# A change to a kernel

A Trainium2 kernel in Tile for eight cores. Each change is traced through the code before it is run; then its result is given, and at the end why.

## The inputs

From the reference program:

~~~python
D_MODEL = 2048
BATCH = 1
SEQ = 256
DEPTH = 1
MIX_WIDTH = D_MODEL
FOURIER_WIDTH = MIX_WIDTH // 2
N_FOURIER_GROUPS = 4
FOURIER_GROUP_DIM = FOURIER_WIDTH // N_FOURIER_GROUPS
ATTN_WIDTH = MIX_WIDTH - FOURIER_WIDTH
HEAD_DIM = 128
N_HEADS = ATTN_WIDTH // HEAD_DIM
WINDOW_DILATIONS = ((128, 1), (512, 4), (2048, 16))
D_FF = 4 * D_MODEL
IN_WIDTH = FOURIER_WIDTH + 3 * ATTN_WIDTH
RMS_EPS = 1e-6
kernel_name = "hybrid_fourier_dilated_alibi_block"
_drawn_inputs = setup_float32
def setup_float32(seed: int = 0) -> dict:
    key = jax.random.key(0)
    ks = jax.random.split(key, 10)
    f32 = jnp.float32
    x = jax.random.normal(ks[0], (BATCH, SEQ, D_MODEL), f32)
    norm_mix_g = 1.0 + 0.02 * jax.random.normal(ks[1], (DEPTH, D_MODEL), f32)
    w_in = jax.random.normal(ks[2], (DEPTH, D_MODEL, IN_WIDTH), f32) * D_MODEL ** -0.5
    w_fourier = jax.random.normal(ks[3], (DEPTH, N_FOURIER_GROUPS, FOURIER_GROUP_DIM, FOURIER_GROUP_DIM), f32) * FOURIER_GROUP_DIM ** -0.5
    w_out = jax.random.normal(ks[4], (DEPTH, MIX_WIDTH, D_MODEL), f32) * MIX_WIDTH ** -0.5
    norm_mlp_g = 1.0 + 0.02 * jax.random.normal(ks[5], (DEPTH, D_MODEL), f32)
    w_up = jax.random.normal(ks[6], (DEPTH, D_MODEL, D_FF), f32) * D_MODEL ** -0.5
    w_down = jax.random.normal(ks[7], (DEPTH, D_FF, D_MODEL), f32) * D_FF ** -0.5
    norm_final_g = 1.0 + 0.02 * jax.random.normal(ks[8], (D_MODEL,), f32)
    return {"x": x, "norm_mix_g": norm_mix_g, "w_in": w_in, "w_fourier": w_fourier,
            "w_out": w_out, "norm_mlp_g": norm_mlp_g, "w_up": w_up, "w_down": w_down,
            "norm_final_g": norm_final_g}
def setup_float32(seed=0):
    import zlib
    import numpy as np
    out = dict(_drawn_inputs(seed))
    spreads = {}
    factors = {'norm_mix_g': 4.899, 'norm_mlp_g': 3.251, 'norm_final_g': 2.863}
    for name, (base, spread) in spreads.items():
        noise = np.random.default_rng([zlib.crc32(name.encode()), seed]).standard_normal(out[name].shape)
        drawn = base * np.exp(spread * noise) if base else spread * noise
        out[name] = __import__('jax').numpy.asarray(drawn.astype(out[name].dtype))
    for name, factor in factors.items():
        out[name] = (out[name] * factor).astype(out[name].dtype)
    return out
def setup_inputs():
    return {k: jnp.asarray(v).astype(jnp.bfloat16) for k, v in setup_float32(0).items()}
~~~

## The kernel

This version passes the check below.

~~~python
import math
import ml_dtypes
import numpy as np
import concourse.bass as bass
from concourse import mybir
from concourse.libnrt import logical_to_physical_core_id, PhysicalAddress
from concourse.replica_groups import get_dma_mask_from_physical
F32 = mybir.dt.float32
BF16 = mybir.dt.bfloat16
ALU = mybir.AluOpType
ACTF = mybir.ActivationFunctionType
AX = mybir.AxisListType
ENG = mybir.EngineType
EPS = 1e-6
SEQ = 256
ACT_SET = 6
GROUPS = [list(range(8))]
def input_shard_spec():
    c8 = ("core_a", "core_b", "hbm")
    cols = ("hbm", "core_a", "core_b")
    return {
        "x": (None, None, "hbm"),
        "norm_mix_g": (None, "hbm"),
        "w_in": (None, "hbm", None),
        "w_fourier": (None, ("core_a", "core_b"), None, "hbm"),
        "w_out": (None, None, cols),
        "norm_mlp_g": (None, cols),
        "w_up": (None, None, c8),
        "w_down": (None, c8, None),
    }
def _tables():
    s = np.arange(SEQ)
    ang = 2.0 * np.pi * ((s[:, None] * s[None, :]) % SEQ) / SEQ
    cs = np.stack([np.cos(ang) / 16.0, np.sin(ang) / 16.0], axis=1)
    cs = cs.reshape(2, 128, 2, SEQ).transpose(1, 0, 2, 3)
    dist = np.abs(s[:, None] - s[None, :])
    count = (dist <= 64).astype(np.float64) + (dist % 4 == 0) + (dist % 16 == 0)
    bias = np.empty((8, 128, 2, SEQ))
    for h in range(8):
        b = np.where(count > 0, -(2.0 ** -(h + 1)) * dist, -1e30)
        bias[h] = b.reshape(2, 128, SEQ).transpose(1, 0, 2)
    count = count.reshape(2, 128, SEQ).transpose(1, 0, 2)
    bf = ml_dtypes.bfloat16
    return (
        np.ascontiguousarray(cs).astype(bf),
        np.ascontiguousarray(bias).astype(bf),
        np.ascontiguousarray(count).astype(bf),
    )
def kernel(tc, ins, outs):
    nc = tc.nc
    with (
        tc.sbuf_pool(name="sb", bufs=1) as sb,
        tc.psum_pool(name="ps", bufs=1) as ps,
    ):
        _body(tc, nc, ins, outs[0], sb, ps)
def _body(tc, nc, ins, out, sb, ps):
    pe, act, dve, pool, sp = nc.tensor, nc.scalar, nc.vector, nc.gpsimd, nc.sync
    def T(shape, name, dtype=BF16):
        return sb.tile(shape, dtype, name=name)
    def P(bank, shape, dtype=F32):
        return ps.tile(shape, dtype, name=f"p{bank}", tag=f"bank{bank}")
    def after(dma, *insts):
        for i in insts:
            tc.add_manual_dep(
                dma.ins,
                i.ins.name,
                mybir.DependencyInfo(mybir.DependencyClass.Sync, mybir.DependencyReason.DATA),
                reason="load pacing",
            )
        return dma
    cs_d, bias_d, cnt_d = (
        nc.inline_tensor(t, name=n) for t, n in zip(_tables(), ("cs_tab", "bias_tab", "cnt_tab"))
    )
    x = T([128, 2, 1024], "x")
    xT = T([128, 8, SEQ], "xT")
    grow = T([32, 128], "grow")
    gT = T([128, 10], "gT", F32)
    ident = T([128, 128], "ident")
    ident32 = T([128, 128], "ident32", F32)
    ones = T([128, 128], "ones")
    ones32 = T([128, 128], "ones32", F32)
    wq, wk, wu_, wv = (T([128, 8, 256], n) for n in ("wq", "wk", "wu_", "wv"))
    bias = T([128, 2, SEQ], "bias")
    cnt = T([128, 2, SEQ], "cnt")
    cs = T([128, 2, 2, SEQ], "cs")
    wf = T([128, 2, 128], "wf")
    wo = T([128, 16, 256], "wo")
    wup = T([128, 2, 4, 2, 1024], "wup")
    wdn = T([128, 4, 8, 512], "wdn")
    g3 = T([64, 512], "g3")
    ssp = T([128, 2], "ssp", F32)
    ssall = T([128, 8, 2], "ssall", F32)
    r_q = T([128, SEQ], "r_q", F32)
    r_k = T([128, SEQ], "r_k", F32)
    r_u = T([128, 2, SEQ], "r_u")
    r_v = T([128, 2, 128], "r_v")
    yf_all = T([128, 8, SEQ], "yf_all")
    ya_all = T([128, 8, SEQ], "ya_all")
    hg_all = [T([128, 8, SEQ], f"hg_all{i}") for i in range(2)]
    ss2_all = T([128, 8, 2], "ss2_all", F32)
    hres = T([128, 2, SEQ], "hres")
    rs = [[T([128, 512], f"rs{t}{c}") for c in range(4)] for t in range(2)]
    fin = [[T([64, 8, 256], f"fin{t}{h}") for h in range(2)] for t in range(2)]
    shared = [ssall, r_q, r_k, r_u, r_v, yf_all, ya_all, *hg_all, ss2_all, hres]
    shared += [*rs[0], *rs[1], *fin[0], *fin[1]]
    S = dict(
        (n, i)
        for i, n in enumerate(
            ["ss", "q", "k", "u", "v", "yf", "ya", "h0", "h1", "ss2", "hres"]
            + [f"rs{t}{c}" for t in range(2) for c in range(4)]
            + [f"f{t}{h}" for t in range(2) for h in range(2)]
        )
    )
    with (
        tc.manual_schedule(),
        tc.collective(replica_groups=GROUPS, shared_outs=[t[:] for t in shared], sems=len(S)) as cc,
    ):
        def gather(name, dst, src, pattern="R p f -> S p R f", **kw):
            inc = cc.remote_dma_broadcast_einops(
                dst, src, remote_sem=cc.sems[S[name]], repeat=pattern, **kw
            )
            cc.wait_inc(cc.sems[S[name]], inc, acquire=[dst])
        def a2a(name, dst, src, pattern):
            inc = cc.remote_dma_broadcast_einops(
                dst, src, remote_sem=cc.sems[S[name]], rearrange=pattern
            )
            cc.wait_inc(cc.sems[S[name]], inc, acquire=[dst])
        chain = []
        def ld(out_, in_, *gates, depth=2):
            i = sp.dma_start(out=out_, in_=in_)
            g = list(gates)
            if depth and len(chain) >= depth:
                g.append(chain[-depth])
            after(i, *g)
            chain.append(i)
            return i
        act.add_instruction(
            mybir.InstLoadActFuncSet(act_func_set_id=ACT_SET, name=nc.get_next_instruction_name())
        )
        xv = ins["x"][0].rearrange("(t p) d -> p t d", p=128)
        for t in range(2):
            act.dma_start(out=x[:, t, :], in_=xv[:, t, :])
        act.dma_start(out=grow[0:8, :], in_=ins["norm_mix_g"].rearrange("o (k p) -> (o k) p", p=128))
        act.dma_start(out=grow[8:10, :], in_=ins["norm_mlp_g"].rearrange("o (k p) -> (o k) p", p=128))
        pid_s = sp.partition_id()
        pair_s = sp.snap(pid_s // 2)
        wi = ins["w_in"][0].rearrange("(k p) c -> p k c", p=128)
        def load_w(tile, base, *gates, depth=2):
            return ld(tile[:], wi[:, :, bass.ds(pair_s * 256 + base, 256)], *gates, depth=depth)
        load_w(wq, 1024)
        load_w(wk, 2048)
        warm = T([128, 512], "warm")
        dve.memset(warm[:], 0.0)
        def fill(bank, n, cols=512):
            p = P(bank, [128, 512])
            for _ in range(n):
                pe.matmul(p[:, 0:cols], lhsT=warm[:, 0:128], rhs=warm[:, 0:cols], start=True, stop=True)
        fill(7, 5)
        dve.memset(ones32[:], 1.0)
        dve.memset(ones[:], 1.0)
        epst = T([128, 1], "epst", F32)
        dve.memset(epst[:], EPS)
        pool.affine_select(
            out=ident32[:], in_=ones32[:], pattern=[[-1, 128]], compare_op=ALU.is_equal,
            fill=0.0, base=0, channel_multiplier=1,
        )
        dve.tensor_copy(ident[:], ident32[:])
        pid_v = dve.partition_id()
        par_v = dve.snap(pid_v % 2)
        oth_v = dve.snap((pid_v + 1) % 2)
        quart_v = dve.snap(pid_v // 2)
        def inv_sqrt(dst, ssum):
            n = dst.shape[0]
            act.activation(dst[:], ssum[:], ACTF.Ln, scale=1.0 / 2048.0, bias=epst[0:n, :])
            act.activation(dst[:], dst[:], ACTF.Exp, scale=-0.5)
        scr = T([128, 1024], "scr")
        scr2 = T([128, 1024], "scr2")
        ssq = T([128, 3], "ssq", F32)
        act.activation(scr[:], x[:, 0, :], ACTF.Square, accum_out=ssp[:, 0:1])
        act.activation(scr[:, 0:512], x[:, 1, 0:512], ACTF.Square, accum_out=ssq[:, 1:2])
        dve.scalar_tensor_tensor(
            scr2[:, 0:512], x[:, 1, 512:1024], 1.0, x[:, 1, 512:1024], ALU.mult, ALU.mult,
            accum_out=ssq[:, 2:3],
        )
        s_ev = dve.tensor_tensor(ssp[:, 1:2], ssq[:, 1:2], ssq[:, 2:3], ALU.add)
        gather("ss", ssall[:], ssp[:])
        ld(bias[:], bias_d[bass.ds(pid_s, 1)].rearrange("o p t k -> (o p) t k"), s_ev)
        load_w(wu_, 0)
        ld(wf[:], ins["w_fourier"][0, 0].rearrange("(k p) e -> p k e", p=128), depth=3)
        ld(cs[:], cs_d[:], depth=3)
        load_w(wv, 3072)
        ld(cnt[:], cnt_d[:])
        wov = ins["w_out"][0].rearrange("(k p) c -> p k c", p=128)
        ld(wo[:, 0:8, :], wov[:, 0:8, :])
        ld(wo[:, 8:16, :], wov[:, 8:16, :])
        wupv = ins["w_up"][0].rearrange("(h q c p) f -> p c q h f", h=2, q=4, c=2, p=128)
        for c in range(2):
            for q in range(4):
                ld(wup[:, c, q, :, :], wupv[:, c, q, :, :])
        wdv = ins["w_down"][0].rearrange("(k p) (c n) -> p c k n", p=128, c=4)
        for c in range(4):
            for hh in range(2):
                ld(wdn[:, c, hh * 4:hh * 4 + 4, :], wdv[:, c, hh * 4:hh * 4 + 4, :])
        g3v = ins["norm_final_g"].rearrange("(c o f) -> c o f", c=4, o=1)
        for c in range(4):
            ld(g3[c * 16:(c + 1) * 16, :], g3v[c].to_broadcast([16, 512]))
        gps = P(6, [128, 16], BF16)
        xps = [P(0, [128, 4, SEQ], BF16), P(1, [128, 4, SEQ], BF16)]
        for t in range(2):
            for k in range(8):
                pe.transpose(
                    xps[k // 4][:, k % 4, t * 128:(t + 1) * 128], x[:, t, k * 128:(k + 1) * 128], ident[:]
                )
            if t == 0:
                pe.transpose(gps[:, 0:10], grow[0:10, :], ident[0:10, 0:10])
                fill(7, 1)
        fill(7, 2)
        dve.tensor_copy(gT[:], gps[:, 0:10])
        for k in range(8):
            if k in (1, 4, 6):
                act.activation(xT[:, k, :], xps[k // 4][:, k % 4, :], ACTF.Copy, scale=gT[:, k:k + 1])
            else:
                dve.tensor_scalar(xT[:, k, :], xps[k // 4][:, k % 4, :], gT[:, k:k + 1], None, ALU.mult)
        sst = T([128, 2], "sst", F32)
        dve.tensor_tensor(sst[:], ssall[:, 0, :], ssall[:, 1, :], ALU.add)
        inv = T([128, 2], "inv", F32)
        inv_sqrt(inv, sst)
        dinv = T([128, 2, 128], "dinv", F32)
        for t in range(2):
            dve.tensor_scalar(dinv[:, t, :], ident32[:], inv[:, t:t + 1], None, ALU.mult)
        xres = T([128, 2, 256], "xres")
        dve.tensor_copy(xres[:], x[:, :, bass.ds(quart_v * 256, 256)])
        def proj_T(bank, w):
            p = P(bank, [128, 2, SEQ])
            for j in range(2):
                for k in range(8):
                    pe.matmul(
                        p[:, j, :], lhsT=w[:, k, j * 128:(j + 1) * 128], rhs=xT[:, k, :],
                        start=(k == 0), stop=(k == 7),
                    )
            return p
        q_ps = proj_T(2, wq)
        ips = P(6, [128, SEQ])
        for t in range(2):
            pe.matmul(
                ips[:, t * 128:(t + 1) * 128], lhsT=ones32[:], rhs=dinv[:, t, :], start=True, stop=True,
            )
        invb = T([128, 1, SEQ], "invb", F32)
        dve.tensor_copy(invb[:, 0, :], ips[:])
        invb2 = invb[:].to_broadcast([128, 2, SEQ])
        q_own, q_snd, k_own, k_snd = (T([128, 1, SEQ], n, F32) for n in ("q_own", "q_snd", "k_own", "k_snd"))
        qs = 128.0 ** -0.5
        dve.scalar_tensor_tensor(q_snd[:], q_ps[:, bass.ds(oth_v, 1), :], qs, invb[:], ALU.mult, ALU.mult)
        dve.scalar_tensor_tensor(q_own[:], q_ps[:, bass.ds(par_v, 1), :], qs, invb[:], ALU.mult, ALU.mult)
        k_ps = proj_T(3, wk)
        dve.tensor_tensor(k_snd[:], k_ps[:, bass.ds(oth_v, 1), :], invb[:], ALU.mult)
        dve.tensor_tensor(k_own[:], k_ps[:, bass.ds(par_v, 1), :], invb[:], ALU.mult)
        u_ps = proj_T(4, wu_)
        um = T([128, 2, SEQ], "um")
        dve.tensor_tensor(um[:], u_ps[:], invb2, ALU.mult)
        ab_ps = P(7, [128, 2, 256])
        for m in range(2):
            for n in range(2):
                for k in range(2):
                    pe.matmul(
                        ab_ps[:, m, n * 128:(n + 1) * 128], lhsT=cs[:, k, n, m * 128:(m + 1) * 128],
                        rhs=wf[:, k, :], start=(k == 0), stop=(k == 1),
                    )
        ab = T([128, 2, 256], "ab")
        act.activation(ab[:, :, 0:128], ab_ps[:, :, 0:128], ACTF.Copy)
        act.activation(ab[:, :, 128:256], ab_ps[:, :, 128:256], ACTF.Copy, scale=-1.0)
        vm = T([128, 2, 2, 128], "vm")
        s_ps = [P(t, [128, SEQ]) for t in range(2)]
        for t in range(2):
            pe.matmul(s_ps[t][:], lhsT=ident[:], rhs=bias[:, t, :], start=True, stop=False)
        def scores():
            qT = T([128, SEQ], "qT", F32)
            kT = T([128, SEQ], "kT", F32)
            dve.tensor_tensor(qT[:], q_own[:, 0, :], r_q[:], ALU.add)
            dve.tensor_tensor(kT[:], k_own[:, 0, :], r_k[:], ALU.add)
            for t in range(2):
                pe.matmul(
                    s_ps[t][:], lhsT=qT[:, t * 128:(t + 1) * 128], rhs=kT[:], start=False, stop=True,
                )
        def project_v():
            v_ps = P(5, [128, 2, 256])
            for t in range(2):
                for k in range(8):
                    pe.matmul(
                        v_ps[:, t, :], lhsT=xT[:, k, t * 128:(t + 1) * 128], rhs=wv[:, k, :],
                        start=(k == 0), stop=(k == 7),
                    )
                act.activation(
                    vm[:, :, t, :], v_ps[:, t, :].rearrange("p (h d) -> p h d", h=2), ACTF.Copy,
                    scale=inv[:, t:t + 1],
                )
        project_v()
        for arm in tc.SwitchCoreId([ENG.Pool], n=128):
            base = arm.logical - arm.logical % 8
            rank = arm.logical % 8
            peer = logical_to_physical_core_id(base + (rank ^ 1))
            pa = PhysicalAddress.from_phys(peer)
            mask = get_dma_mask_from_physical(arm.pa.phys, peer)
            other = 1 - rank % 2
            to = dict(pid=pa.pnc, routing_id=pa.rid, dma_engine_mask=mask)
            cc.remote_dma(r_q[:], q_snd[:, 0, :], remote_sem=cc.sems[S["q"]], **to)
            cc.remote_dma(r_k[:], k_snd[:, 0, :], remote_sem=cc.sems[S["k"]], **to)
            cc.remote_dma(r_u[:], um[:], remote_sem=cc.sems[S["u"]], **to)
            cc.remote_dma(r_v[:], vm[:, other, :, :], remote_sem=cc.sems[S["v"]], **to)
        for n, tl in (("q", r_q), ("k", r_k), ("u", r_u), ("v", r_v)):
            cc.wait_inc(cc.sems[S[n]], 16, acquire=[tl[:]])
        scores()
        nm = T([128, 2], "nm", F32)
        den = T([128, 2], "den", F32)
        p_ = T([128, 2, SEQ], "p_")
        pm = T([128, 2, SEQ], "pm")
        pn = T([128, 2, SEQ], "pn")
        for t in range(2):
            dve.tensor_reduce(nm[:, t:t + 1], s_ps[t][:], AX.X, ALU.max, negate=True)
            act.activation(p_[:, t, :], s_ps[t][:], ACTF.Exp, bias=nm[:, t:t + 1])
        uT = T([128, 2, SEQ], "uT")
        dve.tensor_tensor(uT[:], um[:], r_u[:], ALU.add)
        for t in range(2):
            dve.scalar_tensor_tensor(
                pm[:, t, :], p_[:, t, :], 1.0, cnt[:, t, :], ALU.mult, ALU.mult,
                accum_out=den[:, t:t + 1],
            )
            dve.reciprocal(den[:, t:t + 1], den[:, t:t + 1])
            dve.tensor_scalar(pn[:, t, :], pm[:, t, :], den[:, t:t + 1], None, ALU.mult)
        v = T([128, 2, 128], "v")
        dve.tensor_tensor(
            v[:], vm[:, bass.ds(par_v, 1), :, :].rearrange("p o j t -> p (o j) t"), r_v[:], ALU.add
        )
        pq_ps = P(6, [128, 2, 256])
        pq = T([128, 2, 256], "pq")
        for t in range(2):
            for m in range(2):
                pe.matmul(
                    pq_ps[:, t, :], lhsT=uT[:, m, t * 128:(t + 1) * 128], rhs=ab[:, m, :],
                    start=(m == 0), stop=(m == 1),
                )
        act.activation(pq[:], pq_ps[:], ACTF.Copy)
        pt_ps = P(3, [128, 2, SEQ], BF16)
        for t in range(2):
            for kt in range(2):
                pe.transpose(
                    pt_ps[:, kt, t * 128:(t + 1) * 128], pn[:, t, kt * 128:(kt + 1) * 128], ident[:]
                )
        pT = T([128, 2, SEQ], "pT")
        act.activation(pT[:, 0, :], pt_ps[:, 0, :], ACTF.Copy)
        dve.tensor_copy(pT[:, 1, :], pt_ps[:, 1, :])
        yf_ps = P(2, [128, SEQ])
        for t in range(2):
            for n in range(2):
                pe.matmul(
                    yf_ps[:], lhsT=pq[:, t, n * 128:(n + 1) * 128], rhs=cs[:, t, n, :],
                    start=(t == 0 and n == 0), stop=(t == 1 and n == 1),
                )
        yf = T([128, SEQ], "yf")
        act.activation(yf[:], yf_ps[:], ACTF.Copy)
        gather("yf", yf_all[:], yf[:])
        o_ps = P(7, [128, SEQ])
        for kt in range(2):
            pe.matmul(o_ps[:], lhsT=v[:, kt, :], rhs=pT[:, kt, :], start=(kt == 0), stop=(kt == 1))
        ya = T([128, SEQ], "ya")
        dve.tensor_copy(ya[:], o_ps[:])
        gather("ya", ya_all[:], ya[:])
        h_ps = [P(4, [128, SEQ]), P(5, [128, SEQ])]
        def wo_part(c, part, last):
            src = ya_all if part else yf_all
            for r in range(8):
                pe.matmul(
                    h_ps[c][:], lhsT=wo[:, part * 8 + r, c * 128:(c + 1) * 128], rhs=src[:, r, :],
                    start=False, stop=(last and r == 7),
                )
        for c in range(2):
            for t in range(2):
                pe.matmul(
                    h_ps[c][:, t * 128:(t + 1) * 128], lhsT=xres[:, t, c * 128:(c + 1) * 128], rhs=ident[:],
                    start=(t == 0), stop=False,
                )
            wo_part(c, 0, False)
        fill(6, 4)
        hg = [T([128, SEQ], f"hg{c}") for c in range(2)]
        hb = [T([128, SEQ], f"hb{c}") for c in range(2)]
        hsq = [T([128, SEQ], f"hsq{c}") for c in range(2)]
        for c in range(2):
            wo_part(c, 1, True)
            dve.tensor_scalar(hg[c][:], h_ps[c][:], gT[:, 8 + c:9 + c], None, ALU.mult)
            gather(f"h{c}", hg_all[c][:], hg[c][:])
            act.activation(hsq[c][:], h_ps[c][:], ACTF.Square)
            act.activation(hb[c][:], h_ps[c][:], ACTF.Copy)
        fill(6, 10)
        a_ps = [P(b, [128, 2, SEQ]) for b in (0, 1, 2, 3)]
        aT = T([128, 8, SEQ], "aT")
        def up(c, q, h, f):
            pe.matmul(
                a_ps[f // 2][:, f % 2, :], lhsT=wup[:, c, q, h, f * 128:(f + 1) * 128],
                rhs=hg_all[c][:, q * 2 + h, :], start=(c == 0 and q == 0 and h == 0 and f % 2 == 0),
                stop=(c == 1 and q == 3 and h == 1 and f % 2 == 1),
            )
        for q in range(4):
            for h in range(2):
                for f in range(8):
                    up(0, q, h, f)
        ht_ps = P(6, [128, 2, SEQ], BF16)
        for t in range(2):
            for c in range(2):
                pe.transpose(
                    ht_ps[:, t, c * 128:(c + 1) * 128], hb[c][:, t * 128:(t + 1) * 128], ident[:]
                )
        hs = T([128, 2, SEQ], "hs")
        act.activation(hs[:], ht_ps[:], ACTF.Copy)
        s2_ps = P(7, [128, 2])
        for t in range(2):
            for c in range(2):
                pe.matmul(
                    s2_ps[:, t:t + 1], lhsT=hsq[c][:, t * 128:(t + 1) * 128], rhs=ones[:, 0:1],
                    start=(c == 0), stop=(c == 1),
                )
        s2 = T([128, 2], "s2", F32)
        act.activation(s2[:], s2_ps[:], ACTF.Copy)
        gather("ss2", ss2_all[:], s2[:])
        a2a("hres", hres[:], hs[:], "R (S a) t f -> S (R a) t f")
        for p2 in range(4):
            for q in range(4):
                for h in range(2):
                    for f in (2 * p2, 2 * p2 + 1):
                        up(1, q, h, f)
            ap = a_ps[p2][:]
            ar = T([128, 2, SEQ], f"ar{p2}", F32)
            act.activation(ar[:], ap, ACTF.Relu)
            dve.tensor_tensor(aT[:, 2 * p2:2 * p2 + 2, :], ap, ar[:], ALU.mult)
        sc2 = T([128, 2], "sc2", F32)
        dve.tensor_reduce(sc2[:], ss2_all[:].rearrange("p r t -> p t r"), AX.X, ALU.add)
        dve.tensor_scalar(sc2[:], sc2[:], 1.0 / 2048.0, EPS, ALU.mult, ALU.add)
        rs2 = T([128, 2], "rs2", F32)
        dve.reciprocal(rs2[:], sc2[:])
        sel = T([128, 112], "sel")
        dve.memset(sel[:], 0.0)
        e16 = T([128, 16], "e16", F32)
        dve.tensor_reduce(e16[:], ident32[:].rearrange("p (r a) -> p a r", a=16), AX.X, ALU.add)
        dve.tensor_copy(sel[:, 48:64], e16[:])
        selr = T([128, 2, 2, 2, 16], "selr")
        dve.tensor_copy(
            selr[:], ident[:].rearrange("p (c0 b c1 a) -> p b c1 c0 a", c0=2, b=2, c1=2, a=16)
        )
        gsum = T([64, 4, 16], "gsum", F32)
        for c in range(4):
            dve.tensor_copy(gsum[:, c, :], e16[0:64, :])
        f_ps = [None, None]
        banks = [4, 5, 6, 7]
        def down(p, t, c, ks):
            for k in ks:
                pe.matmul(
                    p[:], lhsT=aT[:, k, t * 128:(t + 1) * 128], rhs=wdn[:, c, k, :],
                    start=(k == 0), stop=(k == 7),
                )
        def down_out(p, t, c):
            d = T([128, 512], f"dn{t}{c}")
            if c % 2 == 0:
                dve.tensor_scalar(d[:], p[:], rs2[:, t:t + 1], None, ALU.mult)
            else:
                act.activation(d[:], p[:], ACTF.Copy, scale=rs2[:, t:t + 1])
            a2a(f"rs{t}{c}", rs[t][c][:], d[:], "R (S a) f -> S (R a) f")
        def fin_start(t):
            f_ps[t] = P(0 if t == 0 else 1, [64, 512])
            for b in range(2):
                pe.matmul(
                    f_ps[t][:, b * 256:(b + 1) * 256],
                    lhsT=selr[:, b].rearrange("p x y a -> p (x y a)"),
                    rhs=hres[:, t, :], start=(b == 0), stop=False,
                )
        def fin_add(t, c, last):
            pe.matmul(
                f_ps[t][:], lhsT=sel[:, 48 - 16 * c:112 - 16 * c], rhs=rs[t][c][:],
                start=False, stop=last,
            )
        def fin_norm(t):
            fs = T([64, 512], f"fs{t}")
            fss = T([64, 1], f"fss{t}", F32)
            act.activation(fs[:], f_ps[t][:], ACTF.Square, accum_out=fss[:])
            g_ps = P(2 + t, [64, 1])
            pe.matmul(g_ps[:], lhsT=gsum[:].rearrange("p c a -> p (c a)"), rhs=fss[:], start=True, stop=True)
            fi = T([64, 1], f"fi{t}", F32)
            inv_sqrt(fi, g_ps)
            for h in range(2):
                fo = T([64, 256], f"fo{t}{h}")
                cols = slice(h * 256, (h + 1) * 256)
                dve.scalar_tensor_tensor(
                    fo[:], f_ps[t][:, cols], fi[:, 0:1], g3[:, cols], ALU.mult, ALU.mult
                )
                gather(f"f{t}{h}", fin[t][h][:], fo[:])
                for c in range(4):
                    (sp if c % 2 == 0 else act).dma_start(
                        out=out[
                            0, t * 128:(t + 1) * 128, c * 512 + h * 256:c * 512 + (h + 1) * 256
                        ].rearrange("(r a) f -> a r f", a=16),
                        in_=fin[t][h][c * 16:(c + 1) * 16, :, :],
                    )
        d0 = [P(banks[c], [128, 512]) for c in range(4)]
        for c in range(4):
            down(d0[c], 0, c, range(6))
        for c in range(4):
            down(d0[c], 0, c, range(6, 8))
            down_out(d0[c], 0, c)
        fin_start(0)
        fin_start(1)
        for c in range(4):
            p = P(banks[c], [128, 512])
            down(p, 1, c, range(8))
            down_out(p, 1, c)
            if c == 0:
                for cc0 in range(4):
                    fin_add(0, cc0, cc0 == 3)
                fin_norm(0)
            elif c > 1:
                fin_add(1, c - 2, False)
        for c in (2, 3):
            fin_add(1, c, c == 3)
        fin_norm(1)
~~~

## The check

Each version is built for the chip and then run in the instruction-level simulator with its race detector on. The run must end, and the outputs must be finite and agree with the reference within bounds. A version can fail by a data race, a semaphore race, a deadlock, NaN or inf, wrong values, a read of memory that it has not written, or a refusal by the build. The simulator fills memory that was never written with NaN and refuses most reads of bytes that still belong to an earlier tile. Tile gives a tile its slot at its first write; tiles of one tag take their slots in the order in which the code first writes them, while other ready work may be reordered; a deadlock over slots is found when the kernel is built.

## Change 1, to the kernel above

~~~diff
--- before.py
+++ after.py
@@ -126,7 +126,7 @@
             )
             cc.wait_inc(cc.sems[S[name]], inc, acquire=[dst])
         chain = []
-        def ld(out_, in_, *gates, depth=2):
+        def ld(out_, in_, *gates, depth=0):
             i = sp.dma_start(out=out_, in_=in_)
             g = list(gates)
             if depth and len(chain) >= depth:
@@ -140,13 +140,13 @@
         xv = ins["x"][0].rearrange("(t p) d -> p t d", p=128)
         for t in range(2):
             act.dma_start(out=x[:, t, :], in_=xv[:, t, :])
-        act.dma_start(out=grow[0:8, :], in_=ins["norm_mix_g"].rearrange("o (k p) -> (o k) p", p=128))
-        act.dma_start(out=grow[8:10, :], in_=ins["norm_mlp_g"].rearrange("o (k p) -> (o k) p", p=128))
+        sp.dma_start(out=grow[0:8, :], in_=ins["norm_mix_g"].rearrange("o (k p) -> (o k) p", p=128))
+        sp.dma_start(out=grow[8:10, :], in_=ins["norm_mlp_g"].rearrange("o (k p) -> (o k) p", p=128))
         pid_s = sp.partition_id()
         pair_s = sp.snap(pid_s // 2)
         wi = ins["w_in"][0].rearrange("(k p) c -> p k c", p=128)
-        def load_w(tile, base, *gates, depth=2):
-            return ld(tile[:], wi[:, :, bass.ds(pair_s * 256 + base, 256)], *gates, depth=depth)
+        def load_w(tile, base, *gates, k=slice(0, 8)):
+            return ld(tile[:, k, :], wi[:, k, bass.ds(pair_s * 256 + base, 256)], *gates)
         load_w(wq, 1024)
         load_w(wk, 2048)
         warm = T([128, 512], "warm")
@@ -178,32 +178,24 @@
         ssq = T([128, 3], "ssq", F32)
         act.activation(scr[:], x[:, 0, :], ACTF.Square, accum_out=ssp[:, 0:1])
         act.activation(scr[:, 0:512], x[:, 1, 0:512], ACTF.Square, accum_out=ssq[:, 1:2])
-        dve.scalar_tensor_tensor(
+        sq_ev = dve.scalar_tensor_tensor(
             scr2[:, 0:512], x[:, 1, 512:1024], 1.0, x[:, 1, 512:1024], ALU.mult, ALU.mult,
             accum_out=ssq[:, 2:3],
         )
-        s_ev = dve.tensor_tensor(ssp[:, 1:2], ssq[:, 1:2], ssq[:, 2:3], ALU.add)
+        dve.tensor_tensor(ssp[:, 1:2], ssq[:, 1:2], ssq[:, 2:3], ALU.add)
         gather("ss", ssall[:], ssp[:])
-        ld(bias[:], bias_d[bass.ds(pid_s, 1)].rearrange("o p t k -> (o p) t k"), s_ev)
+        ld(bias[:], bias_d[bass.ds(pid_s, 1)].rearrange("o p t k -> (o p) t k"), sq_ev)
         load_w(wu_, 0)
-        ld(wf[:], ins["w_fourier"][0, 0].rearrange("(k p) e -> p k e", p=128), depth=3)
-        ld(cs[:], cs_d[:], depth=3)
-        load_w(wv, 3072)
-        ld(cnt[:], cnt_d[:])
+        ld(wf[:], ins["w_fourier"][0, 0].rearrange("(k p) e -> p k e", p=128))
+        ld(cs[:], cs_d[:])
         wov = ins["w_out"][0].rearrange("(k p) c -> p k c", p=128)
-        ld(wo[:, 0:8, :], wov[:, 0:8, :])
-        ld(wo[:, 8:16, :], wov[:, 8:16, :])
         wupv = ins["w_up"][0].rearrange("(h q c p) f -> p c q h f", h=2, q=4, c=2, p=128)
-        for c in range(2):
-            for q in range(4):
-                ld(wup[:, c, q, :, :], wupv[:, c, q, :, :])
         wdv = ins["w_down"][0].rearrange("(k p) (c n) -> p c k n", p=128, c=4)
-        for c in range(4):
-            for hh in range(2):
-                ld(wdn[:, c, hh * 4:hh * 4 + 4, :], wdv[:, c, hh * 4:hh * 4 + 4, :])
-        g3v = ins["norm_final_g"].rearrange("(c o f) -> c o f", c=4, o=1)
-        for c in range(4):
-            ld(g3[c * 16:(c + 1) * 16, :], g3v[c].to_broadcast([16, 512]))
+        g3v = ins["norm_final_g"].rearrange("(o c f) -> o c f", o=1, c=4)
+        def load_wo(q, *gates):
+            ld(wo[:, q * 4:q * 4 + 4, :], wov[:, q * 4:q * 4 + 4, :], *gates)
+        def load_up(c, q, *gates, **kw):
+            ld(wup[:, c, q, :, :], wupv[:, c, q, :, :], *gates, **kw)
         gps = P(6, [128, 16], BF16)
         xps = [P(0, [128, 4, SEQ], BF16), P(1, [128, 4, SEQ], BF16)]
         for t in range(2):
@@ -250,14 +242,20 @@
         invb2 = invb[:].to_broadcast([128, 2, SEQ])
         q_own, q_snd, k_own, k_snd = (T([128, 1, SEQ], n, F32) for n in ("q_own", "q_snd", "k_own", "k_snd"))
         qs = 128.0 ** -0.5
-        dve.scalar_tensor_tensor(q_snd[:], q_ps[:, bass.ds(oth_v, 1), :], qs, invb[:], ALU.mult, ALU.mult)
+        q_ev = dve.scalar_tensor_tensor(q_snd[:], q_ps[:, bass.ds(oth_v, 1), :], qs, invb[:], ALU.mult, ALU.mult)
         dve.scalar_tensor_tensor(q_own[:], q_ps[:, bass.ds(par_v, 1), :], qs, invb[:], ALU.mult, ALU.mult)
+        load_w(wv, 3072, q_ev, k=slice(0, 4))
         k_ps = proj_T(3, wk)
-        dve.tensor_tensor(k_snd[:], k_ps[:, bass.ds(oth_v, 1), :], invb[:], ALU.mult)
+        k_ev = dve.tensor_tensor(k_snd[:], k_ps[:, bass.ds(oth_v, 1), :], invb[:], ALU.mult)
         dve.tensor_tensor(k_own[:], k_ps[:, bass.ds(par_v, 1), :], invb[:], ALU.mult)
+        load_w(wv, 3072, k_ev, k=slice(4, 8))
+        ld(cnt[:], cnt_d[:])
+        load_wo(0)
         u_ps = proj_T(4, wu_)
         um = T([128, 2, SEQ], "um")
-        dve.tensor_tensor(um[:], u_ps[:], invb2, ALU.mult)
+        u_ev = dve.tensor_tensor(um[:], u_ps[:], invb2, ALU.mult)
+        load_wo(1, u_ev)
+        load_wo(2)
         ab_ps = P(7, [128, 2, 256])
         for m in range(2):
             for n in range(2):
@@ -290,10 +288,11 @@
                         v_ps[:, t, :], lhsT=xT[:, k, t * 128:(t + 1) * 128], rhs=wv[:, k, :],
                         start=(k == 0), stop=(k == 7),
                     )
-                act.activation(
+                v_ev = act.activation(
                     vm[:, :, t, :], v_ps[:, t, :].rearrange("p (h d) -> p h d", h=2), ACTF.Copy,
                     scale=inv[:, t:t + 1],
                 )
+            load_wo(3, v_ev)
         project_v()
         for arm in tc.SwitchCoreId([ENG.Pool], n=128):
             base = arm.logical - arm.logical % 8
@@ -363,7 +362,8 @@
         for kt in range(2):
             pe.matmul(o_ps[:], lhsT=v[:, kt, :], rhs=pT[:, kt, :], start=(kt == 0), stop=(kt == 1))
         ya = T([128, SEQ], "ya")
-        dve.tensor_copy(ya[:], o_ps[:])
+        ya_ev = dve.tensor_copy(ya[:], o_ps[:])
+        load_up(0, 0, ya_ev)
         gather("ya", ya_all[:], ya[:])
         h_ps = [P(4, [128, SEQ]), P(5, [128, SEQ])]
         def wo_part(c, part, last):
@@ -386,11 +386,20 @@
         hsq = [T([128, SEQ], f"hsq{c}") for c in range(2)]
         for c in range(2):
             wo_part(c, 1, True)
-            dve.tensor_scalar(hg[c][:], h_ps[c][:], gT[:, 8 + c:9 + c], None, ALU.mult)
+            hg_ev = dve.tensor_scalar(hg[c][:], h_ps[c][:], gT[:, 8 + c:9 + c], None, ALU.mult)
             gather(f"h{c}", hg_all[c][:], hg[c][:])
             act.activation(hsq[c][:], h_ps[c][:], ACTF.Square)
             act.activation(hb[c][:], h_ps[c][:], ACTF.Copy)
         fill(6, 10)
+        load_up(0, 1, hg_ev)
+        for q in range(2, 4):
+            load_up(0, q, depth=2)
+        for q in range(4):
+            load_up(1, q, depth=2)
+        for c in range(4):
+            for hh in range(2):
+                ld(wdn[:, c, hh * 4:hh * 4 + 4, :], wdv[:, c, hh * 4:hh * 4 + 4, :], depth=2)
+        ld(g3[:].rearrange("(a c) f -> a c f", c=4), g3v.to_broadcast([16, 4, 512]), depth=2)
         a_ps = [P(b, [128, 2, SEQ]) for b in (0, 1, 2, 3)]
         aT = T([128, 8, SEQ], "aT")
         def up(c, q, h, f):
@@ -436,18 +445,22 @@
         dve.tensor_scalar(sc2[:], sc2[:], 1.0 / 2048.0, EPS, ALU.mult, ALU.add)
         rs2 = T([128, 2], "rs2", F32)
         dve.reciprocal(rs2[:], sc2[:])
-        sel = T([128, 112], "sel")
+        sel = T([128, 68], "sel")
         dve.memset(sel[:], 0.0)
         e16 = T([128, 16], "e16", F32)
         dve.tensor_reduce(e16[:], ident32[:].rearrange("p (r a) -> p a r", a=16), AX.X, ALU.add)
-        dve.tensor_copy(sel[:, 48:64], e16[:])
-        selr = T([128, 2, 2, 2, 16], "selr")
-        dve.tensor_copy(
-            selr[:], ident[:].rearrange("p (c0 b c1 a) -> p b c1 c0 a", c0=2, b=2, c1=2, a=16)
-        )
-        gsum = T([64, 4, 16], "gsum", F32)
+        dve.tensor_copy(sel[:].rearrange("p (a c) -> p a c", c=4)[:, 0:16, 3], e16[:])
+        selr = T([128, 2, 16, 2, 2], "selr")
+        for b in range(2):
+            dve.tensor_copy(
+                selr[:, b].rearrange("p a y x -> p x y a"),
+                ident[:].rearrange("p (x b y a) -> p b x y a", x=2, b=2, y=2, a=16)[:, b],
+            )
+        b16 = T([64, 16], "b16", F32)
+        dve.tensor_reduce(b16[:], ident32[0:64, 0:64].rearrange("p (a c) -> p a c", c=4), AX.X, ALU.add)
+        gsum = T([64, 16, 4], "gsum", F32)
         for c in range(4):
-            dve.tensor_copy(gsum[:, c, :], e16[0:64, :])
+            dve.tensor_copy(gsum[:, :, c], b16[:])
         f_ps = [None, None]
         banks = [4, 5, 6, 7]
         def down(p, t, c, ks):
@@ -468,20 +481,22 @@
             for b in range(2):
                 pe.matmul(
                     f_ps[t][:, b * 256:(b + 1) * 256],
-                    lhsT=selr[:, b].rearrange("p x y a -> p (x y a)"),
+                    lhsT=selr[:, b].rearrange("p a y x -> p (a y x)"),
                     rhs=hres[:, t, :], start=(b == 0), stop=False,
                 )
         def fin_add(t, c, last):
             pe.matmul(
-                f_ps[t][:], lhsT=sel[:, 48 - 16 * c:112 - 16 * c], rhs=rs[t][c][:],
+                f_ps[t][:], lhsT=sel[:, 3 - c:67 - c], rhs=rs[t][c][:],
                 start=False, stop=last,
             )
+        fss_t = [T([64, 1], f"fss{t}", F32) for t in range(2)]
+        def fin_square(t):
+            fs = T([64, 512], f"fs{t}")
+            act.activation(fs[:], f_ps[t][:], ACTF.Square, accum_out=fss_t[t][:])
         def fin_norm(t):
-            fs = T([64, 512], f"fs{t}")
-            fss = T([64, 1], f"fss{t}", F32)
-            act.activation(fs[:], f_ps[t][:], ACTF.Square, accum_out=fss[:])
+            fss = fss_t[t]
             g_ps = P(2 + t, [64, 1])
-            pe.matmul(g_ps[:], lhsT=gsum[:].rearrange("p c a -> p (c a)"), rhs=fss[:], start=True, stop=True)
+            pe.matmul(g_ps[:], lhsT=gsum[:].rearrange("p a c -> p (a c)"), rhs=fss[:], start=True, stop=True)
             fi = T([64, 1], f"fi{t}", F32)
             inv_sqrt(fi, g_ps)
             for h in range(2):
@@ -491,13 +506,12 @@
                     fo[:], f_ps[t][:, cols], fi[:, 0:1], g3[:, cols], ALU.mult, ALU.mult
                 )
                 gather(f"f{t}{h}", fin[t][h][:], fo[:])
-                for c in range(4):
-                    (sp if c % 2 == 0 else act).dma_start(
-                        out=out[
-                            0, t * 128:(t + 1) * 128, c * 512 + h * 256:c * 512 + (h + 1) * 256
-                        ].rearrange("(r a) f -> a r f", a=16),
-                        in_=fin[t][h][c * 16:(c + 1) * 16, :, :],
-                    )
+                (sp if h == 0 else act).dma_start(
+                    out=out[0, t * 128:(t + 1) * 128, :].rearrange(
+                        "(r a) (c g f) -> g (a c) r f", a=16, c=4, g=2
+                    )[h],
+                    in_=fin[t][h][:],
+                )
         d0 = [P(banks[c], [128, 512]) for c in range(4)]
         for c in range(4):
             down(d0[c], 0, c, range(6))
@@ -510,12 +524,14 @@
             p = P(banks[c], [128, 512])
             down(p, 1, c, range(8))
             down_out(p, 1, c)
-            if c == 0:
+            if c == 1:
                 for cc0 in range(4):
                     fin_add(0, cc0, cc0 == 3)
+                fin_square(0)
+            elif c == 2:
                 fin_norm(0)
-            elif c > 1:
-                fin_add(1, c - 2, False)
-        for c in (2, 3):
+                fin_add(1, 0, False)
+        for c in (1, 2, 3):
             fin_add(1, c, c == 3)
+        fin_square(1)
         fin_norm(1)
~~~

### Trace

1. Hunks in order.
 - `ld` default `depth` goes from 2 to 0.
 - Both `grow` loads move from `act` to `sp`; `load_w` gains a `k` slice.
 - `s_ev` is replaced by `sq_ev`; the loads of `wv`, `cnt`, `wo`, `wup`, `wdn` and `g3` leave the top block; `g3v` becomes [1,4,512]; `load_wo` and `load_up` are defined.
 - `wv` (two halves), `cnt`, and `wo` quarters 0 to 2 are placed behind `q_ev`, `k_ev`, `u_ev`; quarter 3 behind `v_ev`.
 - `load_up(0, 0, ya_ev)`, then the remaining `wup`, `wdn` and one `g3` DMA after `fill(6, 10)`.
 - `sel` [128,68], `selr` [128,2,16,2,2], new `b16`, `gsum` [64,16,4]: output partition changes from c*16+a to a*4+c.
 - `fin_square` is split from `fin_norm`; `fss_t` is allocated earlier.
 - Four output DMAs per (t,h) become one.
 - The tail loop's order of `fin_add`, `fin_square`, `fin_norm` changes (banks 0 to 3).

2. Are all moved loads traced before their first reader?
 - `grow`: written on SP before `pe.transpose(gps[:, 0:10], grow[0:10, :], ...)`.
 - `wv`: k 0:4 and 4:8 cover all eight slices before `project_v()`.
 - `cnt`: before the `pm` instruction.
 - `wo`: quarters 0, 1, 2, 3 give 0:4, 4:8, 8:12, 12:16; the last is issued inside `project_v`, before `wo_part`.
 - `wup`: (0,0), (0,1), (0,2), (0,3), (1,0..3), all before `up`.
 - `wdn`: 4×2 blocks, before `down`. `g3`: before `fin_norm`.
 Each buffer is written once, so Tile's read-after-write tracking closes this.

3. Can an SP gate wait on something that needs a later SP load?
 - `sq_ev` needs only `x`, loaded on ACT.
 - `q_ev` needs `wq`, `xT`, `invb`, and so `grow` and `ssall`: earlier on SP or from Pool.
 - `k_ev` needs `wk`. `u_ev` needs `wu_`, issued right after `bias`.
 - `v_ev` needs both `wv` halves; the second waits on `k_ev`, which precedes `project_v` on PE and DVE.
 - `ya_ev` needs `cnt`, `cs`, `wf`, `bias` and the peer's `r_*`; all those loads sit earlier on every core's SP.
 - `hg_ev`, after the loop, is the c=1 instruction. It needs all of `wo`, `yf_all` and `ya_all`, none of which waits on `wup`.
 No gate points forward, so there is no cycle.

4. Does removing `depth` leave a name or index broken? `load_w` no longer takes `depth`, and no caller passes it. `load_up` forwards `depth=2` through `**kw`, and `chain[-2]` exists by then. `wi[:, k, bass.ds(...)]` gives [128,4,256], matching `tile[:, k, :]`. `pair_s` is a snap on `sp`, and the `wv` loads precede the Pool switch. In-flight loads write disjoint bytes, so pacing was not protecting data.

5. Does the new row order agree everywhere?
 - `sel`: 68 = 17×4; `[:, 0:16, 3]` writes column 4a+3 with `e16[:, a]`. The slice `3 - c:67 - c` has nonzero j where 3-c+j = 4a+3, so j = 4a+c. For c=0 it ends at 67, for c=3 it starts at 0: in bounds, and the `memset` covers the rest.
 - `selr`: formerly column c1*32+c0*16+a, so c = 2·c1+c0. Now column 4a+2y+x, with x=c0 and y=c1: the same c. The copy has shapes [128,2,2,16] on both sides, three free dims.
 - `gsum`: `b16[p, a]` is 1 where p//4 = a; `gsum[p, 4a+c]` therefore sums the four column blocks of one row.
 All three give partition 4a+c.

6. Output DMA: `"(r a) (c g f) -> g (a c) r f"`. With f=256 and g=2, c steps 512 elements; a steps 2048 = 4×512, so (a c) is one step of 512 with count 64. The indexed result is [64,8,256], the shape of `fin[t][h]`. Row r*16+a, columns c*512+h*256: the same addresses the four old DMAs covered. Both halves and both t tile `out` exactly once.

7. The `g3` DMA: `ld(g3[:].rearrange("(a c) f -> a c f", c=4), g3v.to_broadcast([16, 4, 512]), depth=2)`. The destination dims are [4 rows,16], [1 row,4], [1,512]. Values are right: row 4a+c receives block c. Is the partition split legal? The Trainium skill's DMA page warns that an SBUF-side pattern whose non-leading dim steps whole partitions builds and runs but mis-addresses, since partitions come from dim 0. Taken literally, c=1 would land 1024 bytes further along partition 4a, outside the 1024-byte row, and partitions 4a+1..3 would stay NaN.
 Here, however, a's step is exactly 4 times c's step, so the destination is the plain run of 64 rows by 512. The source collapses to [0,16], [1,2048]. Both sides then list the same 32768 elements in the same order, and a destination collapsed to [row,64],[1,512] obeys the dim-0 rule. Whether the builder collapses each side is not printed. This is the one open risk; if it fails, the result is a refusal.

8. Tail order.
 - t=1, c=0: only `down` and `down_out`.
 - c=1: `fin_add(0, 0..3)`, stop on the last, then `fin_square(0)`.
 - c=2: `fin_norm(0)` uses bank 2, then `fin_add(1, 0, False)`.
 - After the loop: c=1, 2, 3 with stop on 3, then the square and norm, bank 3.
 Each t receives four adds. `fin_start` opens bank 0 or 1 with `start` only at b=0; b=1 writes disjoint columns whose bits were just cleared, and later adds accumulate. `a_ps` readers of banks 0 to 3 finish before `aT` is complete.
 `fss_t` is written by `fin_square` before its matmul reads it.

9. Could the ACT-issued output DMA stall the chip? `act.dma_start` for (t=0, h=1) waits on the `f01` gather before ACT's c=3 copy. Every peer's `f01` send needs its `fo01`, whose inputs precede that DMA on its own ACT. The send also follows only traffic that is already independent of c=3. No circle forms. Each name in `S` still has one send and one `wait_inc`, so no semaphore count changes.

10. Engine legality: `b16` is a DVE free-axis reduce on 64 partitions starting at 0. `sel` slices begin at 2-byte multiples, meeting bf16 element alignment. The added fp32 `b16` is small and `sel` shrinks, so space hardly moves.

11. Weighing: loads, gates, row permutation, PSUM groups and semaphores all close. The riskiest access is the partition-split `g3` destination; its collapse to 64 consecutive rows, with equal element order on both sides, is what favours it. The forecast is a pass, with the remaining doubt on that line.

Verdict before the run: it passes the check (chance of passing: 66 in 100).

### Result

The version read memory that it had not written, or went out of bounds.

~~~text
concourse.bass_interp.WorkerFailure: Worker process crashed during simulation: 1 (exit code 1), 2 (exit code 1), 3 (exit code 1), 4 (exit code 1), 5 (exit code 1), 6 (exit code 1), 7 (exit code 1), 8 (exit code 1)
Worker 1 raised ValueError: g3_119: access pattern [[2048, 16], [1, 2048]] at element offset 0, with 2-byte elements, spans bytes [0, 4096) of each partition, counted from the tensor's first byte there, but the tensor's bytes there are [0, 1024). On trn2 a run past the end does not wrap into the next partition: it lands on whatever is allocated after the tensor in the same one. Keep the access inside the tensor, or allocate one tensor that covers the whole range
(The other workers' errors are in this exception's `raised`, and on stderr.)
~~~

## Trying a fix

Step 7 of the trace names the fault. The message's `g3_119` is the `g3` load: `[[2048, 16], [1, 2048]]` keeps the row split's four-row step but merges `c` and `f`, spanning 4096 bytes against 1024. The repair needs one-row steps in dim 0: sixteen four-row loads.

~~~diff
--- before.py
+++ after.py
@@ -400,5 +400,6 @@
             for hh in range(2):
                 ld(wdn[:, c, hh * 4:hh * 4 + 4, :], wdv[:, c, hh * 4:hh * 4 + 4, :], depth=2)
-        ld(g3[:].rearrange("(a c) f -> a c f", c=4), g3v.to_broadcast([16, 4, 512]), depth=2)
+        for a in range(16):
+            ld(g3[a * 4:a * 4 + 4, :], g3v[0], depth=2)
         a_ps = [P(b, [128, 2, SEQ]) for b in (0, 1, 2, 3)]
         aT = T([128, 8, SEQ], "aT")
~~~

Each load writes partitions 4a to 4a+3 with blocks 0 to 3, so dim 0 alone steps partitions and each run stays inside 1024 bytes. All 64 rows are covered once, in the order of `sel`, `selr` and `gsum`. The loads grow from one to sixteen, but their gates point only at earlier loads and no space is added. The merged output DMA and the new selectors were possibly hidden by this refusal, which leaves some doubt. Chance of passing: 83 in 100.

The patched version passed the check.

The run confirms that the sixteen four-row loads cure the fault and that the new selectors and the merged output DMA pass with them; the patched version was not run on a chip. "The repair needs one-row steps in dim 0" is too strict: the message objects to the span inside a partition, not to a four-row step. The patch gives up the single `g3` DMA.

## Why change 1 failed

The deciding rule is that an SBUF access takes its partitions from dim 0 alone, so later dims run along the partition. The Trainium skill's DMA page states it, and the message agrees. In the kernel at the top each `g3` DMA wrote one plain run of 16 rows.

The result on hardware would be wrong as well: the DMA page says, as measured on trn2, that such a DMA builds, runs and mis-addresses.

The trace in hindsight. Step 7 went wrong. It cited the right rule and computed the overrun for c=1, then excused it: "the destination is the plain run of 64 rows by 512". It noted that the collapse was not printed, yet still relied on a and c merging into one partition dim. The rule reads dim 0 as it stands. The same step merged the source's c and f; the destination's c and f have the same steps and counts, so that merge applies there too.

The overrun that the step had computed is an access out of bounds, and the simulator stopped there, before any NaN could come through `g3[:, cols]`.

In step 2 the order is true, since the `g3` load is traced before `fin_norm`, but the claim that each buffer is written once fails for `g3`: by dim 0 the load reaches only 16 of 64 partitions. Step 11 rested its forecast on the same collapse, so it fell with step 7. The row order 4a+c of step 5 holds: the patched version keeps it and passes.

To carry over. When a change merges several SBUF loads into one DMA, write out the [step, count] pairs of the SBUF side: dim 0 alone must cover every partition, and the later dims must stay inside the tensor's row bytes.
